# A change to a kernel

A Trainium2 kernel in Tile. Each change is traced through the code before it is run; then its result is given, and at the end why.

## The reference

~~~python
import jax, jax.numpy as jnp
from jax import lax
import numpy as np
D_MODEL = 2048
BATCH = 1
SEQ = 512
DEPTH = 1
CHUNK = 64
HEAD_DIM = 128
N_HEADS_SB = 8
N_HEADS_FOX = 8
W_SB = N_HEADS_SB * HEAD_DIM
W_FOX = N_HEADS_FOX * HEAD_DIM
MIX_WIDTH = W_SB + W_FOX
IN_COLS = 3 * W_SB + 3 * W_FOX + N_HEADS_FOX
D_FF = 4 * D_MODEL
Q_BLOCK = 128
EPS = 1e-6
kernel_name = "hybrid_stickbreaking_fox_block"
def rmsnorm(x, g):
    xf = x.astype(jnp.float32)
    var = jnp.mean(xf * xf, axis=-1, keepdims=True)
    return (xf * lax.rsqrt(var + EPS) * g.astype(jnp.float32)).astype(x.dtype)
def head_rmsnorm(o, g):
    of = o.astype(jnp.float32)
    of = of * lax.rsqrt(jnp.mean(of * of, axis=-1, keepdims=True) + EPS)
    b, h, s, d = o.shape
    of = jnp.transpose(of, (0, 2, 1, 3)).reshape(b, s, h * d)
    return (of * g.astype(jnp.float32)).astype(o.dtype)
def split_heads(t, n_heads):
    b, s, _ = t.shape
    return jnp.transpose(t.reshape(b, s, n_heads, HEAD_DIM), (0, 2, 1, 3))
def stick_breaking_attention(q, k, v):
    seq = q.shape[2]
    scale = HEAD_DIM ** -0.5
    outs = []
    for i in range(seq // Q_BLOCK):
        end = (i + 1) * Q_BLOCK
        qb = q[:, :, i * Q_BLOCK:end]
        kb = k[:, :, :end]
        vb = v[:, :, :end]
        z = jnp.einsum('bhqd,bhkd->bhqk', qb, kb).astype(jnp.float32) * scale
        t_pos = i * Q_BLOCK + jnp.arange(Q_BLOCK)
        s_pos = jnp.arange(end)
        causal = s_pos[None, :] < t_pos[:, None]
        log_beta = jax.nn.log_sigmoid(z)
        log_keep = jnp.where(causal, jax.nn.log_sigmoid(-z), 0.0)
        rest = lax.cumsum(log_keep, axis=3, reverse=True) - log_keep
        a = jnp.where(causal, jnp.exp(log_beta + rest), 0.0)
        outs.append(jnp.einsum('bhqk,bhkd->bhqd', a.astype(v.dtype), vb))
    return jnp.concatenate(outs, axis=2)
def forgetting_attention(q, k, v, log_f):
    seq = q.shape[2]
    scale = HEAD_DIM ** -0.5
    c = lax.cumsum(log_f.astype(jnp.float32), axis=2)
    outs = []
    for i in range(seq // Q_BLOCK):
        end = (i + 1) * Q_BLOCK
        qb = q[:, :, i * Q_BLOCK:end]
        kb = k[:, :, :end]
        vb = v[:, :, :end]
        z = jnp.einsum('bhqd,bhkd->bhqk', qb, kb).astype(jnp.float32) * scale
        z = z + c[:, :, i * Q_BLOCK:end, None] - c[:, :, None, :end]
        t_pos = i * Q_BLOCK + jnp.arange(Q_BLOCK)
        s_pos = jnp.arange(end)
        causal = s_pos[None, :] <= t_pos[:, None]
        p = jax.nn.softmax(jnp.where(causal, z, -jnp.inf), axis=-1)
        outs.append(jnp.einsum('bhqk,bhkd->bhqd', p.astype(v.dtype), vb))
    return jnp.concatenate(outs, axis=2)
def setup_inputs(seed: int = 0) -> dict:
    key = jax.random.key(seed)
    ks = jax.random.split(key, 12)
    f32 = jnp.float32
    x = jax.random.normal(ks[0], (BATCH, SEQ, D_MODEL), f32)
    g_attn = 1.0 + 0.05 * jax.random.normal(ks[1], (DEPTH, D_MODEL), f32)
    w_in = jax.random.normal(ks[2], (DEPTH, D_MODEL, IN_COLS), f32) * D_MODEL ** -0.5
    b_f = jax.random.uniform(ks[3], (DEPTH, N_HEADS_FOX), f32, 1.0, 4.0)
    g_out_sb = 1.0 + 0.05 * jax.random.normal(ks[4], (DEPTH, W_SB), f32)
    g_out_fox = 1.0 + 0.05 * jax.random.normal(ks[5], (DEPTH, W_FOX), f32)
    w_out = jax.random.normal(ks[6], (DEPTH, MIX_WIDTH, D_MODEL), f32) * MIX_WIDTH ** -0.5
    g_mlp = 1.0 + 0.05 * jax.random.normal(ks[7], (DEPTH, D_MODEL), f32)
    w_up = jax.random.normal(ks[8], (DEPTH, D_MODEL, D_FF), f32) * D_MODEL ** -0.5
    w_down = jax.random.normal(ks[9], (DEPTH, D_FF, D_MODEL), f32) * D_FF ** -0.5
    g_final = 1.0 + 0.05 * jax.random.normal(ks[10], (D_MODEL,), f32)
    return {"x": x, "g_attn": g_attn, "w_in": w_in, "b_f": b_f,
            "g_out_sb": g_out_sb, "g_out_fox": g_out_fox, "w_out": w_out,
            "g_mlp": g_mlp, "w_up": w_up, "w_down": w_down, "g_final": g_final}
def reference(x, g_attn, w_in, b_f, g_out_sb, g_out_fox, w_out, g_mlp, w_up, w_down, g_final):
    o0 = 3 * W_SB
    o1 = o0 + 3 * W_FOX
    for l in range(DEPTH):
        h = rmsnorm(x, g_attn[l])
        proj = jnp.einsum('bsd,de->bse', h, w_in[l])
        qa = split_heads(proj[..., 0:W_SB], N_HEADS_SB)
        ka = split_heads(proj[..., W_SB:2 * W_SB], N_HEADS_SB)
        va = split_heads(proj[..., 2 * W_SB:o0], N_HEADS_SB)
        qf = split_heads(proj[..., o0:o0 + W_FOX], N_HEADS_FOX)
        kf = split_heads(proj[..., o0 + W_FOX:o0 + 2 * W_FOX], N_HEADS_FOX)
        vf = split_heads(proj[..., o0 + 2 * W_FOX:o1], N_HEADS_FOX)
        f_logit = proj[..., o1:].astype(jnp.float32) + b_f[l].astype(jnp.float32)
        log_f = jnp.transpose(jax.nn.log_sigmoid(f_logit), (0, 2, 1))
        o_sb = stick_breaking_attention(qa, ka, va)
        o_fox = forgetting_attention(qf, kf, vf, log_f)
        mixed = jnp.concatenate([head_rmsnorm(o_sb, g_out_sb[l]),
                                 head_rmsnorm(o_fox, g_out_fox[l])], axis=-1)
        x = x + jnp.einsum('bse,ed->bsd', mixed, w_out[l])
        h2 = rmsnorm(x, g_mlp[l])
        u = jax.nn.relu(jnp.einsum('bsd,df->bsf', h2, w_up[l]))
        x = x + jnp.einsum('bsf,fd->bsd', u * u, w_down[l])
    return rmsnorm(x, g_final)
_drawn_inputs = setup_inputs
def setup_inputs(seed=0):
    import zlib
    import numpy as np
    out = dict(_drawn_inputs(seed))
    spreads = {}
    factors = {}
    for name, (base, spread) in spreads.items():
        noise = np.random.default_rng([zlib.crc32(name.encode()), seed]).standard_normal(out[name].shape)
        drawn = base * np.exp(spread * noise) if base else spread * noise
        out[name] = __import__('jax').numpy.asarray(drawn.astype(out[name].dtype))
    for name, factor in factors.items():
        out[name] = (out[name] * factor).astype(out[name].dtype)
    return out
~~~

## The kernel

This version passes the check below. Parts that the changes do not touch are left out, as marked.

~~~python
from contextlib import ExitStack
import concourse.bass as bass
import concourse.tile as tile
from concourse import mybir
from concourse._compat import with_exitstack
from concourse.masks import make_identity
F32 = mybir.dt.float32
F32R = mybir.dt.float32r
AF = mybir.ActivationFunctionType
ALU = mybir.AluOpType
PSUM = bass.MemoryType.PSUM
P = 128
NT = 512
TB = NT // P
D = 2048
KC = D // P
NH = 8
# ... lines 18 to 21 left out
WSB = NH * P
O1 = 6 * WSB
NU = DFF // P // 2
NV = 3 * P
# ... lines 26 to 28 left out
def block_kernel(ctx, tc, x, g_attn, w_in, b_f, g_out_sb, g_out_fox, w_out, g_mlp, w_up, w_down, g_final, y):
    nc = tc.nc
    pe, act, dve, pool, sp = nc.tensor, nc.scalar, nc.vector, nc.gpsimd, nc.sync
# ... lines 32 to 34 left out
    cp = ctx.enter_context(tc.tile_pool(name="const", bufs=1))
# ... lines 36 to 42 left out
    def split(hi, lo, src, scale=None):
# ... lines 44 to 51 left out
    def hi_lo(n):
        turn[0] += 1
        i = turn[0] % (3 + len(more_parts))
        if i >= 3:
            return [w[:, :n] for w in more_parts[i - 3]()]
        return [wp.tile([P, 2 * NT], F32R, tag=f"w{c}", name=f"w{c}")[:, :n] for c in "hl"]
    def mm3(out, sh, sl, mh, ml, first, last):
        pe.matmul(out, sh, mh, start=first, stop=False, skip_group_check=True)
        pe.matmul(out, sh, ml, start=False, stop=False, skip_group_check=True)
        return pe.matmul(out, sl, mh, start=False, stop=last, skip_group_check=True)
    def rsqrt(out, v, a, b):
        act.activation(a, v, AF.Ln)
        act.activation(a, a, AF.Exp, scale=-0.5)
# ... lines 65 to 89 left out
    sums = cp.tile([P, TB, 4], F32, name="ss1")
    ss1, last_sum, before_last = sums[:, :, :2], sums[:, 0, 2:3], sums[:, 1, 2:3]
# ... lines 92 to 101 left out
    form1 = ctx.enter_context(tc.tile_pool(name="form1", bufs=1, reuse_waits="tile"))
    h4 = [[form1.tile([P, 4, NT], F32R, tag=EARLY[2 * i + j], name=f"h{c}{i}") for j, c in enumerate("HL")] for i in range(KC // 4)]
    hH, hL = ([h4[k // 4][c][:, k % 4, :] for k in range(KC)] for c in range(2))
# ... lines 105 to 107 left out
    K8 = KC // 2
# ... lines 109 to 113 left out
        def at(self, t, f, *args):
            self.jobs.append((t, len(self.jobs), f, args))
# ... lines 116 to 118 left out
    class Piece:
        def __init__(self, src, a, b):
            self.src, self.a, self.b = src, a, b
        def load(self):
            self.raw = wp.tile([P, self.a, self.b], F32, tag="wraw", name="wraw")
            sp.dma_start(self.raw, self.src)
        def source(self):
            return self.raw
        def cast(self):
            self.hi, self.lo = (w.rearrange("p (a b) -> p a b", a=self.a) for w in hi_lo(self.a * self.b))
            act.copy(self.hi, self.source())
        def low(self):
            lows[0] = dve.tensor_tensor(self.lo, self.source(), self.hi.bitcast(F32), op=ALU.subtract)
        def plan(self, plan, load, cast, low):
            plan.at(load, self.load)
            plan.at(cast, self.cast)
            plan.at(low, self.low)
            return self
    def q_piece(i, which, half):
        h = order[i]
        c0 = (o0 if h >= NH else 0) + h % NH * P + which * WSB
# ... lines 140 to 151 stand in the diff
        x12, f5 = (vf.tile([P, K8, 2 * P], F32, tag=f"e{i}", name=name) for i, name in ((1, "x12"), (2, "f5")))
        def bank(c):
            return vps["xyz".index(c)].tile([P, 2, NT], F32, tag=c, name=f"v{c}")
        def vtile(i):
            return vq[min(i, 1)].tile([P, K8, NV], F32, tag=f"q{i}", name=f"q{i}")
        def stored(i):
            return vq[0].tile([P, 2, NV], F32, tag=f"s{i}", name=f"s{i}")
        vrows = w_in.rearrange("(s a p) c -> s p a c", s=2, p=P)
        xr_cm = tc.tile_pool(name="xr", bufs=1, side="right", reuse_waits="tile")
        xr = xr_cm.__enter__()
        xt = [xr.tile([P, 2, TB, NT], F32, name=f"x{c}") for c in "ab"]
        plan = Plan()
        def x_block(k):
            c = k // 4
            return xt[c % 2][:, c // 2]
        def load_x(k, n):
# ... lines 168 to 179 stand in the diff
            act.mul(hH[k], turned[k], g_in[:, k:k + 1])
        def x_low(k):
            dve.scalar_tensor_tensor(hL[k], turned[k], g_in[:, k:k + 1], hH[k].bitcast(F32), op0=ALU.mult, op1=ALU.subtract)
        def x_more(k):
            dve.tensor_scalar(x1[:, :, k, :], turned[k].rearrange("p (s n) -> p s n", s=2), g_in[:, k:k + 1], None, op0=ALU.mult)
        def x_right(k):
# ... lines 186 to 206 stand in the diff
                a, b = (hH[j], piece.hi) if part == "hh" else (hH[j], piece.lo) if part == "hl" else (hL[j], piece.hi)
                pe.matmul(first_ps[t][:, :m], a[:, ts], b[:, i, :], start=j == 0 and part == "hh", stop=False, skip_group_check=True)
        def first_values(j, piece, i, half):
            for t in (2 * half, 2 * half + 1):
                ts = slice(t * P, (t + 1) * P)
                mm3(first_ps[t][:, :m], hH[j][:, ts], hL[j][:, ts], piece.hi[:, i, :], piece.lo[:, i, :], j == 0, j == KC - 1)
        seq = [j for k in range(K8) for j in (k, k + K8)]
        t0, step = 6.5, 1.93
        mm_at = {j: t0 + step * n for n, j in enumerate(seq)}
        pieces = {}
        for j in (0, K8, 1, K8 + 1):
            pieces[j] = Piece(w_rows[j % K8][:, j // K8:j // K8 + 1, c0:c0 + m], 1, m), 0
        for k in range(2, K8):
# ... lines 220 to 227 stand in the diff
            t, j = mm_at[k], k + K8
            for jj, dt in ((k, 0.0), (j, step)):
                if k == 0:
                    for part, wait in zip(("hh", "hl", "lh"), (0.0, 0.6, 1.1)):
                        plan.at(t + dt + wait, first_part, jj, *pieces[jj], part)
                    continue
                for half in range(2):
                    plan.at(t + dt + 0.74 * half, first_values, jj, *pieces[jj], half)
# ... lines 236 to 242 stand in the diff
                w9 = pieces[9][0]
                jobs = [(-1.9, turn_x, k), (-1.85, w.cast), (-1.8, x_high, k), (-1.6, w.low), (-1.5, x_low, k), (-0.75, x_more, k),
                        (-0.8, turn_x, j), (-0.4, w9.cast), (-0.3, x_high, j), (0.3, w9.low), (0.4, x_right, j), (0.85, x_low, j), (1.6, x_sum, j)]
            else:
                dt = mm_at[k - 1] - t
                jobs = [(-2.95, turn_x, k), (-2.2, x_high, k), (-1.5, x_low, k), (-0.75, x_more, k),
                        (-1.02, turn_x, j), (-0.3, x_high, j), (0.4, x_right, j), (0.85, x_low, j), (1.6, x_sum, j),
                        (dt - 1.5, w.cast), (dt - 0.05, w.low)]
                if k > 3:
                    jobs.append((-14.0, w.load))
            for dt, f, *args in jobs:
# ... lines 254 to 268 stand in the diff
        def load_rows():
            i = 0
            for r in (g[0].rearrange("(h p) -> h p", p=P) for g in (g_mlp, g_out_sb, g_out_fox)):
                sp.dma_start(rows_[i:i + r.shape[0], :], r)
                i += r.shape[0]
            sp.dma_start(bf, b_f.to_broadcast([P, NH]))
        def take_rows():
# ... lines 276 to 290 stand in the diff
            if i == 0:
                first_v[0] = wp.tile([P, TB, 2 * P], F32, tag="wraw", name="v0")
            act.copy(first_v[0][:, 2 * i:2 * i + 2], ps[:, :, :2 * P])
# ... lines 294 to 301 stand in the diff
                self.a, self.b, self.first = 2, NV, first
# ... lines 303 to 308 stand in the diff
                dve.tensor_tensor(out, u, v, op=ALU.subtract)
            def left(self, k):
                p = self.p
                if p in (1, 2, 4):
                    i, j = {1: (0, 0), 2: (1, 0), 4: (1, 1)}[p]
                    return [h[k + i * K8][:, j * 2 * P:(j + 1) * 2 * P] for h in (hH, hL)]
                return [h[:, k, :] for h in S[p]]
            def multiply(self):
                ps = self.T[0]
                for t in range(2):
                    ts = slice(t * P, (t + 1) * P)
                    for i in range(2):
                        k = self.a0 + i
                        lh, ll = self.left(k)
                        mm3(ps[:, t, :NV], lh[:, ts], ll[:, ts], self.hi[:, i, :], self.lo[:, i, :],
# ... lines 324 to 345 stand in the diff
        PLACES = {5: (3, 4), 6: (5, 6), 7: (1, 2)}
        f3 = []
        def last_sum_of_x(a):
            f = wp.tile([P, 4, 2 * P], F32, tag="wraw", name="f3")
            dve.tensor_tensor(f, x12[:, a], x11[:, a], op=ALU.subtract)
            f3.append(f)
        def form_tiles(p):
            if p == 3:
                t_ = vf.tile([P, 2, K8, 2 * P], F32R, tag="e0", name="s3")
# ... lines 355 to 365 left out
        def make_left(p, high, low):
            for i in range(2):
                plan.at(TV + high[i], form_high, p, i)
                plan.at(TV + low[i], form_low, p, i)
        keep = {}
        def saved(name, tile_, T, t0):
# ... lines 372 to 374 left out
        def added(name, T, t0, group, j):
            out = keep[name]
            for i in range(2):
                dve.scalar_tensor_tensor(out[:, i, :], T[0][:, i, :NV], r1s[0][:, t0 + i:t0 + i + 1], out[:, i, :], op0=ALU.mult, op1=ALU.add)
            sp.dma_start(vd[group][:, t0:t0 + 2, j * NV:(j + 1) * NV], out)
        r1s = [None]
        r1_ab = [cp.tile([P, TB], F32, name=f"r1{c}") for c in "vab"]
        def r1_begin():
# ... lines 383 to 388 stand in the diff
            v, a, b = r1_ab
            dve.scalar_tensor_tensor(b, a, -0.5, v, op0=ALU.mult, op1=ALU.mult)
# ... lines 391 to 450 stand in the diff
    up_cm = tc.tile_pool(name="u", bufs=1, side="right", reuse_waits="tile")
    up = up_cm.__enter__()
    with tc.tile_pool(name="att", bufs=1, side="right", reuse_waits="tile") as at, \
            tc.tile_pool(name="attp", bufs=1, space=PSUM, reuse_waits="tile") as atp:
# ... lines 455 to 459 left out
        rb = at.tile([P, NT], F32, name="rb")
        cq = at.tile([P, TB, NH], F32, name="cq")
# ... lines 462 to 468 stand in the diff
        pool.affine_select(out=tri, in_=tri, compare_op=ALU.is_gt, fill=1.0, base=0, pattern=[[-1, P]], channel_multiplier=1)
        one = at.tile([P, P], F32, tag="ul5", name="one")
        pool.memset(one, 1.0)
        def widen_r1():
            w = now["rw"] = at.tile([P, NT], F32, tag="uh4", name="rw")
            for t in range(TB):
                dve.tensor_copy(w[:, t * P:(t + 1) * P], r1[:, t:t + 1].to_broadcast([P, P]))
        def turn_r1():
            now["rb"] = atp.tile([P, NT], F32, tag="o", name="trb")
            for t in range(TB):
                pe.transpose(now["rb"][:, t * P:(t + 1) * P], now["rw"][:, t * P:(t + 1) * P], ident)
        def gates_1():
# ... lines 481 to 484 left out
        def gates_2():
# ... lines 486 to 490 left out
        def gates_3():
# ... lines 492 to 496 left out
        def gates_4():
            act.copy(cq, now["cps"][:, :, :NH])
            dve.tensor_tensor(cq, cq, now["cps"][:, :, NH:], op=ALU.add)
        def gates_5():
            cT = now["cT"] = atp.tile([P, NT], F32, tag="o", name="cT")
            for t in range(TB):
                pe.transpose(cT[:NH, t * P:(t + 1) * P], cq[:, t, :], ident)
        def gates_6():
# ... lines 505 to 516 stand in the diff
            if which:
                dve.tensor_tensor(f, ps, rb, op=ALU.mult)
            else:
                dve.scalar_tensor_tensor(f, ps, SCALE, rb, op0=ALU.mult, op1=ALU.mult)
        def high_u(i, which):
            u_of[i, which] = u_tile(i % 2 * 2 + which)
            act.copy(u_of[i, which][0], now["qf"])
        def low_u(i, which):
            hi, lo = u_of[i, which]
# ... lines 526 to 528 left out
        def load_v(n):
            group, i = [(0, 0), (1, 0), (1, 1), (1, 2), (2, 0), (2, 1), (2, 2)][n]
            now["vr"] = at.tile([P, TB, 2 * P], F32, tag="vr", name="vr")
# ... lines 532 to 546 left out
        def rows(w):
# ... lines 548 to 552 left out
        class Head:
# ... lines 554 to 563 left out
            def plan_sb(self, plan, t):
# ... lines 565 to 568 left out
                def soft():
                    act.activation(self.w, self.w, AF.Exp, scale=-1.0)
                    act.activation(self.w, self.w, AF.Ln, bias=1.0)
                def maxed():
# ... lines 573 to 583 left out
            def plan_fox(self, plan, t):
                h = self.h - NH
                def load():
                    self.cb = at.tile([P, NT], F32, tag="ul5", name="cb")
                    sp.dma_start(self.cb, ckd[h:h + 1, :].to_broadcast([P, NT]))
# ... lines 589 to 593 left out
                def maxed():
# ... lines 595 to 599 left out
                def soft():
                    for i, r in enumerate(rows(self.w)):
                        act.activation(r, r, AF.Exp, bias=self.mx[:, i:i + 1], accum_out=self.l[:, i:i + 1])
                def scale():
# ... lines 604 to 610 stand in the diff
                pt = self.pt = atp.tile([P, 1536], F32, tag="s", name="pt")
                for j in range(TB):
# ... lines 613 to 624 left out
            def product(self):
                v, hs = v_of[self.i // 2], slice(self.i % 2 * P, (self.i % 2 + 1) * P)
                if self.i == 2 * NH - 1:
                    oq = atp.tile([P, 1536], F32, tag="s", name="oq")
                    self.o, self.q = oq[:, :NT], oq[:, NT:2 * NT]
                else:
                    self.o, self.q = atp.tile([P, NT], F32, tag="o", name="o"), None
                for j in range(TB):
                    n = NT - j * P
                    js = slice(OFF_T[j], OFF_T[j] + n)
                    last_heads[0] = mm3(self.o[:, j * P:], v[0][:, j, hs], v[1][:, j, hs], self.ph[:, js], self.pl[:, js], j == 0, j == TB - 1)
# ... lines 636 to 668 left out
        class WeightSums:
            def __init__(self, m, ds, place):
                self.m, self.ds, self.place, self.n = m, ds, place, len(ds) * NT
            def load(self, sides=(0, 1)):
                if 0 in sides:
                    self.b = self.place()
                    self.q = [self.b[:, i] for i in range(4)]
                for s in sides:
                    src = w_out[(2 * self.m + s) * P:(2 * self.m + s + 1) * P].rearrange("p (j c) -> p j c", j=2)
                    sp.dma_start(self.b[:, 2 * s:2 * s + 2], src[:, :, self.ds[0] * NT:self.ds[0] * NT + self.n])
            def high(self, i):
                self.both = at.tile([P, 2, NT], F32R, tag="thi", name="tboth")
                act.copy(self.both[:, 0], self.q[(0, 2)[i]][:, :NT])
            def low(self, i):
                dve.tensor_tensor(self.both[:, 1], self.q[(0, 2)[i]][:, :NT], self.both[:, 0].bitcast(F32), op=ALU.subtract)
                sp.dma_start(wraws[i][:, self.m // 2, :, self.m % 2], self.both.bitcast(F32))
            def sum(self, i):
                out, u, v = ((0, 1, 0), (1, 3, 1), (3, 3, 0), (2, 2, 3))[i]
                dve.tensor_tensor(self.q[out], self.q[u], self.q[v], op=ALU.subtract)
            def high_6(self):
                self.hi = at.tile([P, 2, NT], F32R, tag="thi", name="thi")[:, 0]
                act.copy(self.hi, self.q[3][:, :NT])
            def low_6(self):
                t2 = self.q[3][:, :NT]
                dve.tensor_tensor(t2.bitcast(F32R), t2, self.hi.bitcast(F32), op=ALU.subtract)
                sp.dma_start(whigh[:, self.m // 2, self.m % 2], self.hi.bitcast(F32))
            def store(self, q0=0, q1=4):
                sp.dma_start(wsums[:, self.m // 2, q0:q1, self.ds[0]:self.ds[0] + len(self.ds), self.m % 2],
# ... lines 697 to 706 stand in the diff
            t = TPER * n
            w = WeightSums(m, (d,), lambda: at.tile([P, 2, 1280], F32, tag="ws", name="ws")
                           .rearrange("p a b -> p (a b)")[:, :4 * NT].rearrange("p (q n) -> p q n", q=4))
            jobs = [(17.6 if n == 8 else 8.3, w.load)]
# ... lines 711 to 715 left out
            else:
                at_ = (23.7, 24.4, 25.1, TPER + 2.4) if n > 8 else [TPER + dt for dt in (2.4, 3.1, 6.4, 7.1)]
# ... lines 718 to 722 left out
                banks = [accs[1].tile([P, NT], F32, tag="acc", name="accv") for _ in range(2)]
# ... lines 724 to 734 left out
        TRI, TPER = 0.681, 27.05
        heads = [Head(i) for i in range(2 * NH)]
        T0 = 0.0
        begin_ = [T0 - 21.8] + [T0 + 0.0 + TPER * n for n in range(2 * NH)]
        for n in range(2 * NH + 1):
            t = TPER * n
            i_s, i_o = n - 1, n - 2
# ... lines 742 to 762 stand in the diff
            else:
                pieces = []
                for a in range(4):
                    c = v_columns(order[2 * NH - 2])
                    k0 = 4 * a
                    w = Piece(w_in[k0 * P:(k0 + 4) * P, c:c + 2 * P].rearrange("(a p) c -> p a c", p=P), 4, 2 * P)
                    cast, low = ((-11.7, -6.9), (0.3, 3.3), (9.0, 10.0), (13.0, 14.5))[a]
# ... lines 770 to 800 left out
        for i, dt in ((2 * NH - 2, 1.0), (2 * NH - 1, 3.0)):
            H = heads[i]
            plan.at(t_end + dt, H.product)
            plan.at(t_end + dt + 2.0, H.square)
            plan.at(t_end + dt + 3.7, H.square_low)
# ... lines 806 to 813 stand in the diff
        for m in range(4, NH):
            half(m, 0, 2 * m - 1)
            half(m, 1, 2 * m)
# ... lines 817 to 819 left out
    for cm in acc_cms[::-1]:
        cm.__exit__(None, None, None)
    form2 = ctx.enter_context(tc.tile_pool(name="form2", bufs=1, reuse_waits="tile"))
    class form:
        @staticmethod
        def tile(*args, tag, **kwargs):
            return (form1 if tag in EARLY else form2).tile(*args, tag=tag, **kwargs)
# ... lines 827 to 829 left out
    F = {p: [None, None] for p in A_ORDER}
    def f_parts(p, a):
        t_ = F[p][a // 2 % 2]
# ... lines 833 to 836 left out
    sm = ctx.enter_context(tc.tile_pool(name="sm", bufs=2, reuse_waits="tile"))
    xp_cm = tc.tile_pool(name="xp", bufs=1, reuse_waits="tile")
    xp = xp_cm.__enter__()
    ops, turns = ExitStack(), ExitStack()
    trp = turns.enter_context(tc.tile_pool(name="tr1", bufs=2, space=PSUM, side="right", reuse_waits="tile"))
# ... lines 842 to 868 left out
        def load(self, i, a=slice(0, KC // 2)):
            if a.start == 0:
                self.raw = rw.tile([P, KC // 2, 2 * P], F32, tag="rw", name="wu")
                self.b.append([self.raw[:, :, j * P:(j + 1) * P] for j in range(2)])
            sp.dma_start(self.raw[:, a], self.rows[i][:, a])
# ... lines 874 to 914 left out
        def product(self, p):
            ins = self.multiply(p, self.parts(p))
            self.finish(p)
            return ins
# ... lines 919 to 979 left out
    aps, bps, cps = (ops.enter_context(tc.tile_pool(name=f"{c}ps", bufs=1, space=PSUM, reuse_waits="tile")) for c in "abc")
    A, B, C = (q.tile([P, 2, NT], F32, name=f"acco{c}") for c, q in zip("abc", (aps, bps, cps)))
    A, B = (A, B), (B, A)
# ... lines 983 to 988 left out
        t_ = pool_.tile([P, 2, 2 * NT], F32R, tag=tag, name="wx")
        return [t_[:, 0], t_[:, 1]]
    px_cm = tc.tile_pool(name="px", bufs=1, reuse_waits="tile")
    px = px_cm.__enter__()
    def out_piece(p, db, m0):
        hi, lo = (w.rearrange("p (a b) -> p a b", a=2) for w in hi_lo(2 * NT))
# ... lines 995 to 1003 left out
        ps = {2: B[db], 5: C, 3: C}.get(p, A[db])
# ... lines 1005 to 1029 left out
        q, ps = {1: ((0, 0), A[db]), 5: ((1, 1), C), 6: ((0, 1), A[db]), 2: ((0, 0), B[db]), 7: ((1, 1), A[db]),
                 3: ((0, 1), C), 4: ((1, 0), A[db])}[p]
# ... lines 1032 to 1035 left out
        x_ = quarter[t0, j]
# ... lines 1037 to 1039 left out
            tr = trp.tile([P, 2, 2 * P], F32, tag="tr", name="tr1")
# ... lines 1041 to 1050 left out
        t0, n, x_ = squares.pop(0)
# ... lines 1052 to 1058 left out
    for db in range(2):
# ... lines 1060 to 1083 left out
        for i, p in enumerate(G_ORDER):
# ... lines 1085 to 1099 left out
            if db == 0 and p == 5:
# ... lines 1101 to 1103 left out
                rw = ctx.enter_context(tc.tile_pool(name="rw", bufs=5, side="right", reuse_waits="tile"))
# ... lines 1105 to 1134 left out
    ups_cm = tc.tile_pool(name="ups", bufs=2, space=PSUM, reuse_waits="tile")
# ... lines 1136 to 1213 left out
        ps = M1[db] if p == 1 else dps.tile([P, 2, NT], F32, tag="dps", name="accd")
# ... lines 1215 to 1262 left out
    hx = ctx.enter_context(tc.tile_pool(name="hx", bufs=1, reuse_waits="tile"))
    more_parts.append(lambda: parts_at(hx, "hx"))
    sg_cm = tc.tile_pool(name="sg", bufs=1, reuse_waits="tile")
    sg.append(sg_cm.__enter__())
    turns.close()
    mps_cm = tc.tile_pool(name="mps", bufs=1, space=PSUM, side="right", reuse_waits="tile")
# ... lines 1269 to 1291 left out
        if w is not None and k not in srcs and k not in rooms:
# ... lines 1293 to 1295 left out
        if w is not None and k not in rooms:
# ... lines 1297 to 1300 left out
        if w is not None and k in srcs:
# ... lines 1302 to 1354 left out
    mps2_cm = tc.tile_pool(name="mps2", bufs=1, space=PSUM, side="right", reuse_waits="tile")
    mps2 = mps2_cm.__enter__()
    M1.append(mps2.tile([P, 2, NT], F32, tag="m1", name="m1_1"))
    dps_cm = tc.tile_pool(name="dps", bufs=2, space=PSUM, reuse_waits="tile")
# ... lines 1359 to 1379 left out
    pieces = [(p, db) for db in range(2) for p in (2, 3, 7, 4)]
# ... lines 1381 to 1387 left out
    with tc.manual_schedule(engines={pe.engine, act.engine, dve.engine}):
        for k in range(-4, len(down)):
# ... lines 1390 to 1417 left out
            if g == 2 and spare is None:
                sg_cm.__exit__(None, None, None)
                spare = ctx.enter_context(tc.tile_pool(name="spare", bufs=1, reuse_waits="tile"))
# ... lines 1421 to 1451 left out
        for ps, cols in zip(banks, parts):
# ... lines 1453 to 1457 left out
        for j, (ps, cols) in enumerate(zip(banks, parts)):
# ... lines 1459 to 1481 left out
        act.activation(a, a, AF.Exp, scale=-0.5)
# ... lines 1483 to 1539 left out
    for cm in (dps_cm, mps2_cm, mps_cm):
# ... lines 1541 to 1550 left out
    arrays, args = {}, []
# ... lines 1552 to 1563 left out
~~~

## The check

Each version is built for the chip and then run in the instruction-level simulator with its race detector on. The run must end, and the outputs must be finite and agree with the reference within bounds. A version can fail by a data race, a semaphore race, a deadlock, NaN or inf, wrong values, a read of memory that it has not written, or a refusal by the build. The simulator fills memory that was never written with NaN and refuses most reads of bytes that still belong to an earlier tile. Tile gives a tile its slot at its first write; tiles of one tag take their slots in the order in which the code first writes them, while other ready work may be reordered; a deadlock over slots is found when the kernel is built.

## Change 1, to the kernel above

~~~diff
--- before.py
+++ after.py
@@ -140,12 +140,26 @@
         return Piece(w_in[half * K8 * P:(half + 1) * K8 * P, c0:c0 + P].rearrange("(a p) c -> p a c", p=P), K8, P)
     manual = tc.manual_schedule(engines={pe.engine, act.engine, dve.engine, sp.engine})
     manual.__enter__()
-    first_piece = q_piece(0, 0, 0)
+    acc_cms = [tc.tile_pool(name="acca", bufs=2, space=PSUM, reuse_waits="tile")]
+    accs = [acc_cms[0].__enter__()]
+    acc_turn = [0]
+    class acc:
+        @staticmethod
+        def tile(*args, **kwargs):
+            acc_turn[0] += 1
+            return accs[1 - acc_turn[0] % 2].tile(*args, **kwargs)
+    ps_of = {}
+    def project(i, which, piece, half, k0, k1):
+        if half == 0 and k0 == 0:
+            ps_of[i, which] = acc.tile([P, NT], F32, tag="acc", name="accq")
+        for a in range(k0, k1):
+            k = half * K8 + a
+            mm3(ps_of[i, which], piece.hi[:, a, :], piece.lo[:, a, :], hH[k], hL[k], k == 0, k == KC - 1)
+    first_pieces = [q_piece(0, which, half) for which, half in ((0, 0), (0, 1), (1, 0))]
     with ExitStack() as stage:
         vf = stage.enter_context(tc.tile_pool(name="vf", bufs=1, reuse_waits="tile"))
         vq = [stage.enter_context(tc.tile_pool(name="vq0", bufs=1, side="right", reuse_waits="tile"))]
         vps = [stage.enter_context(tc.tile_pool(name=f"v{c}", bufs=1, space=PSUM, reuse_waits="tile")) for c in "xyz"]
-        trp = stage.enter_context(tc.tile_pool(name="tr0", bufs=2, space=PSUM, reuse_waits="tile"))
         HALVES = slice(0, 4), slice(4, 8)
         x1 = vf.tile([P, 2, K8, 2 * P], F32, tag="e0", name="x1")
         x11, x21 = x1[:, 0], x1[:, 1]
@@ -168,12 +182,12 @@
             i = k % 4
             sp.dma_start(x_block(k)[:, :, i * P:(i + n) * P], xq[:, :, k * P:(k + n) * P])
         def columns(out, v, n):
-            ps = trp.tile([P, NT], F32, tag="tr", name="trg")
+            ps = accs[0].tile([P, NT], F32, tag="acc", name="trg")
             pe.transpose(ps[:, :n], v, ident[:n, :n])
             dve.tensor_copy(out, ps[:, :n])
         turned = {}
         def turn_x(k):
-            ps = turned[k] = trp.tile([P, NT], F32, tag="tr", name="tr")
+            ps = turned[k] = accs[0].tile([P, NT], F32, tag="acc", name="tr")
             for t in range(TB):
                 pe.transpose(ps[:, t * P:(t + 1) * P], x_block(k)[:, t, k % 4 * P:(k % 4 + 1) * P], ident)
         def x_high(k):
@@ -186,21 +200,23 @@
             act.mul(x12[:, k - K8, :], turned[k][:, :2 * P], g_in[:, k:k + 1])
         def x_sum(k):
             dve.scalar_tensor_tensor(f5[:, k - K8, :], turned[k][:, 2 * P:], g_in[:, k:k + 1], x21[:, k - K8, :], op0=ALU.mult, op1=ALU.add)
-        def square_x(half, t):
+        def square_x(half, t, out=None):
             x_ = xt[half][:, :, t, :]
-            act.activation(x_, x_, AF.Square, accum_out=ss1[:, t, half:half + 1])
+            act.activation(x_ if out is None else out, x_, AF.Square, accum_out=ss1[:, t, half:half + 1])
         Y, Z = bank("y"), bank("z")
         first_ps = [Y[:, 0], Y[:, 1], Z[:, 0], Z[:, 1]]
         w_rows = w_in.rearrange("(s a p) c -> a p s c", s=2, p=P)
         c0, m = v_columns(order[0]), 2 * P + NH
         w_of = {}
-        still = f5[:, K8 - 1, :P]
         idle_ps = bank("x")
+        still = hi_lo(2 * P)[0]
         def settle():
-            dve.memset(still, 0.0)
+            zero = f5[:, 0, :]
+            dve.memset(zero, 0.0)
+            dve.tensor_copy(still, zero)
         def keep_busy(n):
             for _ in range(n):
-                pe.matmul(idle_ps[:, 0, :P // 2], still, still[:, :P // 2], start=True, stop=True)
+                pe.matmul(idle_ps[:, 0, :2 * P], still[:, :P], still, start=True, stop=True)
         def first_part(j, piece, i, part):
             for t in range(TB):
                 ts = slice(t * P, (t + 1) * P)
@@ -220,8 +236,8 @@
             w = Piece(w_rows[k][:, :, c0:c0 + m], 2, m)
             pieces[k], pieces[k + K8] = (w, 0), (w, 1)
         begin = [(load_x, 0, 1), (pieces[0][0].load,), (load_x, 8, 2), (pieces[8][0].load,), (load_x, 1, 1),
-                 (pieces[1][0].load,), (pieces[9][0].load,), (load_x, 2, 2), (load_x, 10, 2), (pieces[2][0].load,), (pieces[3][0].load,),
-                 (load_x, 4, 4), (load_x, 12, 4)]
+                 (pieces[1][0].load,), (load_x, 2, 2), (pieces[9][0].load,), (load_x, 10, 2), (pieces[2][0].load,),
+                 (load_x, 4, 4), (pieces[3][0].load,), (load_x, 12, 4)]
         for i, (f, *args) in enumerate(begin):
             plan.at(-50 + i, f, *args)
         for k in range(K8):
@@ -236,7 +252,7 @@
             w = pieces[k][0]
             if k == 0:
                 w8 = pieces[8][0]
-                jobs = [(-64.5, keep_busy, 13), (-5.0, turn_x, k), (-4.9, keep_busy, 3), (-4.1, w.cast), (-4.0, x_high, k),
+                jobs = [(-64.5, keep_busy, 9), (-5.0, turn_x, k), (-4.9, keep_busy, 3), (-4.1, w.cast), (-4.0, x_high, k),
                         (-3.9, w.low), (-3.5, x_low, k), (-3.3, x_more, k), (0.1, turn_x, j), (0.2, w8.cast), (0.25, x_high, j),
                         (0.3, w8.low), (0.4, x_low, j), (0.6, x_sum, j), (0.85, x_right, j)]
             elif k == 1:
@@ -254,15 +270,26 @@
                 plan.at(t + dt, f, *args)
         plan.at(-60, settle)
         plan.at(-55, columns, g_in, g_rows, KC)
-        for t in range(TB):
-            plan.at(mm_at[4 + t] + 0.8, square_x, 0, t)
+        for i in range(TB + 1):
+            plan.at(mm_at[2 + i] + 0.8, square_x, i // TB, i % TB, idle_ps)
         quads = {1: {}, 2: {}}
-        def load_quadrant(group, name, i):
-            t_ = quads[group][name] = vtile(i)
+        early_11 = []
+        def load_rows_of(t_, group, name, a, b=None):
             s, j = int(name[0]) - 1, int(name[1]) - 1
             c0 = v_columns(order[2 if group == 1 else 8]) + j * NV
-            for a in range(0, K8, 2):
-                sp.dma_start(t_[:, a:a + 2], vrows[s][:, a:a + 2, c0:c0 + NV])
+            b = a if b is None else b
+            sp.dma_start(t_[:, b:b + 2], vrows[s][:, a:a + 2, c0:c0 + NV])
+        def load_quadrant(group, name, i, rows=range(0, K8, 2)):
+            if rows[0] == 0:
+                quads[group][name] = vtile(i)
+            for a in rows:
+                load_rows_of(quads[group][name], group, name, a)
+        def load_early():
+            for half in range(2):
+                early_11.append(vf.tile([P, 4, NV], F32, tag=f"e{5 + half}", name="early"))
+                for a in range(0, 4, 2):
+                    load_rows_of(early_11[half], 1, "11", 4 * half + a, a)
+        plan.at(mm_at[6] + 0.5, load_early)
         plan.at(mm_at[5], load_quadrant, 1, "21", 0)
         TV = mm_at[KC - 1] + step - 0.2
         rows_ = xr.tile([KC + 2 * NH, P], F32, name="rows")
@@ -276,15 +303,15 @@
             columns(g_rest, rows_, KC + 2 * NH)
             dve.tensor_scalar(g_rest[:, KC:], g_rest[:, KC:], -0.5 / P, None, op0=ALU.mult)
         plan.at(mm_at[5] + 0.5, load_rows)
-        plan.at(TV + 0.6, take_rows)
+        plan.at(TV + 3.05, take_rows)
         def sums_of_x(p, a):
             out, u, v = {7: (x21, x11, x21), 6: (x11, f5, x11)}[p]
             dve.tensor_tensor(out[:, a], u[:, a], v[:, a], op=ALU.subtract)
         plan.at(mm_at[5] + 2.0, sums_of_x, 7, HALVES[0])
         plan.at(mm_at[6] + 2.0, sums_of_x, 6, HALVES[0])
-        plan.at(TV + 0.9, sums_of_x, 7, HALVES[1])
-        for t in range(TB):
-            plan.at(TV - 2.4 + (0, 1.8, 3.6, 5.6)[t], square_x, 1, t)
+        plan.at(TV + 0.8, sums_of_x, 7, HALVES[1])
+        for t in range(1, TB):
+            plan.at(TV + (0, -1.0, 1.0, 3.2)[t], square_x, 1, t)
         S = {}
         first_v = [None]
         def copy_first(i, ps):
@@ -294,8 +321,8 @@
             act.copy(gates[:, 2 * i:2 * i + 2], ps[:, :, 2 * P:m])
             if i == 1:
                 sp.dma_start(vd[0], first_v[0])
-        plan.at(TV + 4.3, copy_first, 0, Y)
-        plan.at(TV + 6.5, copy_first, 1, Z)
+        plan.at(TV + 5.1, copy_first, 0, Y)
+        plan.at(TV + 7.8, copy_first, 1, Z)
         class Product(Piece):
             def __init__(self, p, group, a, T, first):
                 self.p, self.a0, self.T, self.group = p, a, T, group
@@ -303,6 +330,8 @@
                 self.names = {1: ("11",), 2: ("21",), 3: ("22",), 5: ("11", "12", "11"), 6: ("11", "22", "11"),
                               4: ("21", "21", "11"), 7: ("12", "22", "12")}[p]
             def source(self):
+                if self.p == 1 and self.group == 1:
+                    return early_11[self.a0 // 4][:, self.a0 % 4:self.a0 % 4 + 2]
                 return quads[self.group][self.names[0]][:, self.a0:self.a0 + 2]
             def sum(self):
                 out, u, v = (quads[self.group][n][:, self.a0:self.a0 + 4] for n in self.names)
@@ -324,22 +353,32 @@
                             self.first and k == 0, k == K8 - 1)
         def new_bank(T, c):
             T[0] = bank(c)
-        TP = 8.45
-        def product(p, group, T, t, new=None, leads=(6.4, 4.2, 2.6)):
+        TP, TQ = 8.45, 5.45
+        STARTS = {1: {2: 0, 1: TP, 5: 2 * TP, 6: 3 * TP + TQ, 4: 4 * TP + 2 * TQ, 7: 5 * TP + 2 * TQ, 3: 6 * TP + 2 * TQ}}
+        END = 7 * TP + 2 * TQ
+        STARTS[2] = {p: END + i * TP for i, p in enumerate((2, 1, 5, 6, 4, 7, 3))}
+        TE = TV + END + 7 * TP
+        QA, QB = 3 * TP, 4 * TP + TQ
+        CASTS = {2: (-3.2, -2.4, 0.1, 2.2), 1: (4.25, 6.4, 8.5, 10.6), 5: (12.65, 14.8, 16.9, 19.0), 6: (23.2, 25.35, 30.8, 32.9),
+                 4: (37.2, 39.3, 44.7, 46.8), 7: (48.9, 51.0, 53.1, 55.2), 3: (57.3, 59.4, 61.6, 63.7)}
+        LOWS = {2: (-1.9, -1.0, 2.0, 4.2), 1: (5.5, 7.25, 9.3, 12.0), 5: (14.15, 16.9, 19.0, 20.0), 6: (26.2, 27.2, 32.3, 34.5),
+                4: (38.4, 42.2, 46.1, 47.6), 7: (50.3, 52.6, 54.0, 56.2), 3: (58.2, 60.3, 62.5, 65.8)}
+        SUMS = {5: (10.25, 15.1), 6: (20.95, 28.1), 4: (35.4, 39.3), 7: (44.4, 48.6)}
+        def product(p, group, T, new=None, leads=(6.4, 4.2, 2.6)):
+            t = TV + STARTS[group][p]
             if new is not None:
                 plan.at(t - 0.01, new_bank, T, new)
             for n, a in enumerate(range(0, K8, 2)):
                 w = Product(p, group, a, T, new is not None)
                 tm = t + TP / 4 * n
-                if len(w.names) > 1 and a % 4 == 0:
-                    plan.at(tm - leads[0], w.sum)
-                if group == 1 and p == 2:
-                    plan.at(t + (-3.3, -1.5, 0.3, 2.3)[n], w.cast)
-                    plan.at(t + (-1.5, -0.3, 2.2, 4.0)[n], w.low)
-                elif group == 1 and p == 1:
-                    plan.at(t + (-3.35, -1.25, 0.85, 2.95)[n], w.cast)
-                    plan.at(t + (-2.45, -0.15, 1.95, 4.15)[n], w.low)
+                if group == 1:
+                    if len(w.names) > 1 and a % 4 == 0:
+                        plan.at(TV + SUMS[p][a // 4], w.sum)
+                    plan.at(TV + CASTS[p][n], w.cast)
+                    plan.at(TV + LOWS[p][n], w.low)
                 else:
+                    if len(w.names) > 1 and a % 4 == 0:
+                        plan.at(tm - leads[0], w.sum)
                     plan.at(tm - leads[1], w.cast)
                     plan.at(tm - leads[2], w.low)
                 plan.at(tm, w.multiply)
@@ -383,6 +422,8 @@
             v, a, b = r1_ab
             dve.tensor_reduce(v, ss1, axis=mybir.AxisListType.X, op=ALU.add)
             dve.tensor_scalar(v, v, 1.0 / D, EPS, op0=ALU.mult, op1=ALU.add)
+        def r1_power():
+            v, a, b = r1_ab
             act.activation(a, v, AF.Ln)
             act.activation(a, a, AF.Exp, scale=-0.5)
         def take_r1():
@@ -391,60 +432,61 @@
             dve.tensor_tensor(b, b, a, op=ALU.mult)
             dve.scalar_tensor_tensor(v, b, 1.5, a, op0=ALU.add, op1=ALU.mult)
             r1s[0] = v
-        plan.at(TV + 5.0, r1_begin)
-        plan.at(TV + 7.5, take_r1)
-        plan.at(TV + 2.5, sums_of_x, 6, HALVES[1])
+        plan.at(TV + 5.2, r1_begin)
+        plan.at(TV + 7.3, r1_power)
+        plan.at(TV + 8.3, take_r1)
+        plan.at(TV + 3.0, sums_of_x, 6, HALVES[1])
         for i in range(2):
-            plan.at(TV + (3.1, 25.9)[i], last_sum_of_x, HALVES[i])
+            plan.at(TV + (31.1, 33.3)[i], last_sum_of_x, HALVES[i])
         def third():
             return wp.tile([P, 2, NV], F32, tag="wraw", name="s2")
         def open_quads():
             xr_cm.__exit__(None, None, None)
             vq.append(stage.enter_context(tc.tile_pool(name="vq1", bufs=1, side="right", reuse_waits="tile")))
-            for name, i in (("11", 1), ("12", 2), ("22", 3)):
-                load_quadrant(1, name, i)
+            for half in (range(0, 4, 2), range(4, K8, 2)):
+                load_quadrant(1, "11", 1, half)
+                load_quadrant(1, "12", 2, half)
+            load_quadrant(1, "22", 3)
         plan.at(TV + 3.6, open_quads)
         for group in (1, 2):
-            t = TV + 7 * TP * (group - 1)
+            at_ = {p: TV + t for p, t in STARTS[group].items()}
+            end = TV + (END if group == 1 else END + 7 * TP)
+            one = group == 1
             T = {c: [None] for c in "xyz"}
             X4 = [None]
-            product(2, group, T["x"], t, "x", (6.9, 4.3, 2.4) if group == 2 else (0, 0, 0))
-            plan.at(t + TP + (5.0 if group == 1 else 0.6), saved, "11", lambda: stored(0), T["x"], 0)
-            product(1, group, T["y"], t + TP, "y")
-            plan.at(t + 2 * TP + (4.6 if group == 1 else 0.6), added, "11", T["y"], 0, group, 0)
-            product(5, group, T["z"], t + 2 * TP, "z")
-            plan.at(t + 3 * TP + 0.6, saved, "22", lambda: stored(1), T["z"], 2)
-            product(6, group, T["y"], t + 3 * TP)
-            plan.at(t + 4 * TP + 0.6, saved, "12", lambda: stored(0), T["y"], 0)
-            product(4, group, X4, t + 4 * TP, "x")
-            product(7, group, T["y"], t + 5 * TP)
-            plan.at(t + 6 * TP + 0.5, added, "22", T["y"], 2, group, 1)
-            plan.at(t + 6 * TP + 0.5, saved, "21", third, T["y"], 2)
-            plan.at(t + 6 * TP + 1.9, added, "21", X4, 2, group, 0)
-            product(3, group, T["z"], t + 6 * TP)
-            plan.at(t + 7 * TP + 0.6, added, "12", T["z"], 0, group, 1)
-            if group == 1:
-                make_left(5, (8.0, 10.2), (9.2, 11.8))
-                make_left(6, (12.5, 18.5), (16.2, 20.0))
-                make_left(7, (28.4, 31.5), (30.0, 33.2))
-                make_left(3, (40.0, 44.0), (42.2, 46.0))
-                plan.at(t + 5 * TP - 1.0, load_quadrant, 2, "21", 0)
-                plan.at(t + 5 * TP - 0.9, load_quadrant, 2, "11", 1)
-                plan.at(t + 6 * TP - 1.0, load_quadrant, 2, "12", 2)
-                plan.at(t + 7 * TP - 1.0, load_quadrant, 2, "22", 3)
-        first_piece.plan(plan, TV + 13 * TP, TV + 14 * TP - 3.5, TV + 14 * TP - 1.5)
+            product(2, group, T["x"], "x", (6.9, 4.3, 2.4))
+            plan.at(TV + 13.5 if one else at_[1] + 0.6, saved, "11", lambda: stored(0), T["x"], 0)
+            product(1, group, T["y"], "y")
+            plan.at(TV + 23.8 if one else at_[5] + 0.6, added, "11", T["y"], 0, group, 0)
+            product(5, group, T["z"], "z")
+            plan.at(TV + 26.2 if one else at_[6] + 0.6, saved, "22", lambda: stored(1), T["z"], 2)
+            product(6, group, T["y"])
+            plan.at(TV + 40.1 if one else at_[4] + 0.6, saved, "12", lambda: stored(0), T["y"], 0)
+            product(4, group, X4, "x")
+            product(7, group, T["y"])
+            plan.at(TV + 63.0 if one else at_[3] + 0.5, added, "22", T["y"], 2, group, 1)
+            plan.at(TV + 62.5 if one else at_[3] + 0.5, saved, "21", third, T["y"], 2)
+            plan.at(TV + 64.0 if one else at_[3] + 1.9, added, "21", X4, 2, group, 0)
+            product(3, group, T["z"])
+            plan.at(end + 0.6, added, "12", T["z"], 0, group, 1)
+        make_left(5, (9.3, 11.5), (12.95, 17.8))
+        make_left(6, (15.6, 17.8), (25.0, 29.9))
+        make_left(7, (38.0, 41.3), (41.0, 43.2))
+        make_left(3, (45.6, 47.7), (52.8, 55.0))
+        for piece, load, cast, low in zip(first_pieces, (5.9, 6.0, END + 6 * TP), (21.1, 35.0, END + 7 * TP - 3.5), (22.55, 37.15, END + 7 * TP - 1.5)):
+            piece.plan(plan, TV + load, TV + cast, TV + low)
+        plan.at(TV + QA, project, 0, 0, first_pieces[0], 0, 0, K8)
+        plan.at(TV + QB, project, 0, 0, first_pieces[1], 1, 0, K8)
+        plan.at(TV + 51.2, load_quadrant, 2, "21", 0)
+        plan.at(TV + 51.3, load_quadrant, 2, "11", 1)
+        plan.at(TV + 60.5, load_quadrant, 2, "12", 2)
+        plan.at(TV + END - 1.0, load_quadrant, 2, "22", 3)
         plan.run()
     manual.__exit__(None, None, None)
     manual = tc.manual_schedule(engines={pe.engine, act.engine, dve.engine})
     manual.__enter__()
-    acc_cms = [tc.tile_pool(name=f"acc{c}", bufs=2, space=PSUM, reuse_waits="tile") for c in "ab"]
-    accs = [cm.__enter__() for cm in acc_cms]
-    acc_turn = [0]
-    class acc:
-        @staticmethod
-        def tile(*args, **kwargs):
-            acc_turn[0] += 1
-            return accs[1 - acc_turn[0] % 2].tile(*args, **kwargs)
+    acc_cms.append(tc.tile_pool(name="accb", bufs=2, space=PSUM, reuse_waits="tile"))
+    accs.append(acc_cms[1].__enter__())
     mixp_cm = tc.tile_pool(name="mix", bufs=1, side="right", reuse_waits="tile")
     mixp = mixp_cm.__enter__()
     mixed = mixp.tile([P, 2 * NH, NT], F32, name="mixed")
@@ -462,7 +504,7 @@
         lf = at.tile([P, TB, 2 * NH], F32R, name="lf")
         fe = at.tile([P, TB, NH], F32, name="fe")
         r1, fl = r1s[0], gates
-        u_of, v_of, ps_of, now = {}, {}, {}, {}
+        u_of, v_of, now = {}, {}, {}
         plan = Plan()
         tri = at.tile([P, P], F32, tag="uh5", name="tri")
         pool.memset(tri, 0.0)
@@ -505,12 +547,6 @@
             ckT = at.tile([NH, NT], F32, tag="ul4", name="ckT")
             act.mul(ckT, now["cT"][:NH, :], -1.0)
             sp.dma_start(ckd, ckT)
-        def project(i, which, piece, half, k0, k1):
-            if half == 0 and k0 == 0:
-                ps_of[i, which] = acc.tile([P, NT], F32, tag="acc", name="accq")
-            for a in range(k0, k1):
-                k = half * K8 + a
-                mm3(ps_of[i, which], piece.hi[:, a, :], piece.lo[:, a, :], hH[k], hL[k], k == 0, k == KC - 1)
         def scale_u(i, which):
             f = now["qf"] = at.tile([P, NT], F32, tag="uh4", name="qf")
             ps = ps_of.pop((i, which))
@@ -604,7 +640,7 @@
                     dve.reciprocal(self.l, self.l)
                     for i, r in enumerate(rows(self.w)):
                         dve.tensor_scalar(r, r, self.l[:, i:i + 1], None, op0=ALU.mult)
-                for dt, f in ((-4.0, load), (10.85, start), (14.6, maxed), (16.8, soft), (20.1, scale)):
+                for dt, f in ((-4.0 if self.i else -1.5, load), (10.85, start), (14.6, maxed), (16.8, soft), (20.1, scale)):
                     plan.at(t + dt, f)
             def turn(self):
                 w = self.w
@@ -697,10 +733,14 @@
                              self.b[:, q0:q1].rearrange("p q (d c) -> p q d c", c=NT))
         def whole(m, t):
             w = WeightSums(m, (0, 1), lambda: mixed[:, :NH].rearrange("p (q a) n -> p q (a n)", a=2))
-            for dt, f in ((-15.0 if m else 6.5, lambda: w.load((0,))), (2.7 if m else 6.6, lambda: w.load((1,))),
-                          (21.5, lambda: w.high(0)), (22.3, lambda: w.low(0)), (TPER + 1.75, lambda: w.high(1)),
-                          (TPER + 2.5, lambda: w.low(1)), (TPER + 3.3, lambda: w.sum(0)), (TPER + 6.7, lambda: w.sum(1)), (TPER + 6.8, lambda: w.store(0, 2)),
-                          (TPER + 9.2, lambda: w.sum(2)), (TPER + 17.5, lambda: w.sum(3)),
+            loads, first, second = ((-15.0, 2.7), (21.5, 22.3, TPER + 3.3), (TPER + 1.75, TPER + 2.5, TPER + 6.7)) if m else \
+                ((16.4, 16.5), (TPER + 1.75, TPER + 2.5, TPER + 3.3), (TPER + 5.8, TPER + 6.6, TPER + 7.3))
+            for i in range(2):
+                plan.at(t + loads[i], w.load, (i,))
+            for i, at_ in enumerate((first, second)):
+                for dt, f in zip(at_, (w.high, w.low, w.sum)):
+                    plan.at(t + dt, f, i)
+            for dt, f in ((second[2] + 0.1, lambda: w.store(0, 2)), (TPER + 9.2, lambda: w.sum(2)), (TPER + 17.5, lambda: w.sum(3)),
                           (2 * TPER + 1.75, w.high_6), (2 * TPER + 2.5, w.low_6), (2 * TPER + 2.6, lambda: w.store(2, 4))):
                 plan.at(t + dt, f)
         def half(m, d, n):
@@ -742,21 +782,21 @@
             if n < 2 * NH:
                 pieces = []
                 for a, (which, hf) in enumerate(((0, 0), (0, 1), (1, 0), (1, 1))):
-                    if n + a == 0:
-                        pieces.append(first_piece)
+                    if n == 0 and a < 3:
+                        pieces.append(first_pieces[a])
                         continue
                     cast, low = ((-11.7, -6.9), (0.3, 5.4), (5.6, 10.9), (12.45, 13.95))[a]
                     if n == 1 and a == 0:
                         cast, low = -7.0, -5.0
                     if n == 0:
-                        cast, low = ((0, 0), (0.3, 1.5), (3.0, 5.0), (10.9, 13.0))[a]
+                        cast, low = 16.3, 18.2
                     pieces.append(q_piece(n, which, hf).plan(plan, t + cast - 16, t + cast, t + low))
                 marks = [(0, 0, 1, 0.0), (0, 1, 6, 2.6), (0, 6, 8, 8.4), (1, 0, 8, 9.75), (2, 0, 8, 15.2), (3, 0, 4, 20.6), (3, 4, 8, 24.4)]
                 if n == 0:
-                    marks = [(0, 0, 8, 5.3), (1, 0, 4, 10.7), (1, 4, 8, 13.4), (2, 0, 8, 16.2), (3, 0, 8, 21.6)]
+                    marks = [(2, 0, 2, 16.2), (2, 2, 8, 17.6), (3, 0, 4, 21.6), (3, 4, 8, 24.3)]
                 for a, k0, k1, dt in marks:
                     plan.at(t + dt, project, n, (0, 0, 1, 1)[a], pieces[a], a % 2, k0, k1)
-                for which, dt in ((0, 21.4), (1, TPER + 0.3)):
+                for which, dt in ((0, 21.4 if n else 19.0), (1, TPER + 0.3)):
                     plan.at(t + dt, scale_u, n, which)
                     plan.at(t + dt + 0.75, high_u, n, which)
                     plan.at(t + dt + 1.45, low_u, n, which)
@@ -806,8 +846,8 @@
             plan.at(t_end + dt + 4.5, H.norm_sums)
             plan.at(t_end + dt + 5.0, H.norm_1)
             plan.at(t_end + dt + 6.3, H.norm_2)
-        for dt, f in ((5.4, widen_r1), (6.0, turn_r1), (6.7, lambda: act.copy(rb, now["rb"])), (6.8, gates_1), (8.0, gates_2), (10.8, gates_3),
-                      (12.0, gates_4), (13.4, gates_5), (14.0, gates_6)):
+        for dt, f in ((16.25, widen_r1), (17.0, turn_r1), (17.5, lambda: act.copy(rb, now["rb"])), (17.1, gates_1), (17.9, gates_2), (21.5, gates_3),
+                      (22.0, gates_4), (24.2, gates_5), (24.8, gates_6)):
             plan.at(dt, f)
         for m in range(4):
             whole(m, TPER * 2 * m)
~~~

### Trace

**Step 1. Inventory, in diff order.**
- PSUM pool `acca` (2 banks) opens before the stage and replaces `tr0`. `acc` and `project` move up, and there are three `first_pieces`.
- `columns` and `turn_x` take tag `acc` of `accs[0]`.
- `square_x` gains `out`; five calls write `idle_ps`.
- `still` becomes an F32R `wh` tile from `hi_lo`; `settle` zeroes `f5[:, 0, :]` and copies it.
- The load order in `begin` changes. `load_early` fills vf tags `e5`, `e6`.
- `take_rows`, `sums_of_x`, `square_x`, `copy_first` and the r1 jobs get new times.
- The group 1 schedule becomes the tables `STARTS`, `CASTS`, `LOWS`, `SUMS`, with projections at `QA`, `QB`.
- `accb` opens after the stage.
- Phase 2: fewer pieces at n=0, later gates, a later first `cb` load, `whole` rewritten.

**Step 2. PSUM space.** Stage: `acca` 2 banks, x, y, z 2 each: 8. Phase 2: `acca` 2, `accb` 2, `s` (1536 fp32) 3, `o` 1: 8. Does `acc.tile` index a missing `accs[1]` in the stage? The first call has `acc_turn`=1, so `accs[0]`. The second is `project(0, 1, ...)` at phase 2 time 16.2, after `accs.append`. In the stage `project` creates a tile only for half 0 with k0=0, hence once. Space and index both fit.

**Step 3. `still`.** `settle` is at -60; the first `keep_busy` is at 6.5-64.5 = -58, the second at 1.6. The memset and copy write all 256 columns first. The operands `still[:, :P]` and `still` are F32R written by a copy, and the output has 256 columns in one bank. The unused low tile is never written, so it takes no slot. The piece 0 cast at 2.4 follows the last read. One effect remains: `turn[0]` starts one higher, shifting the rotation over `more_parts` late in the kernel. Those append points are left out, so the shift cannot be checked.

**Step 4. Squares.** `idle_ps` is [P,2,512], and so is `xt[half][:, :, t, :]`. ScalarE writes fp32, which PSUM accepts. The calls for i=0..4 cover half 0 t=0..3 and half 1 t=0; t=1..3 of half 1 follow in place. Thus all eight `ss1` cells are written. Do in-place squares destroy x before its transposes? mm_at[7]=33.52, so the last `turn_x` is at 32.5; TV=37.18, so the first in-place square is at 36.18, behind it. The last `idle_ps` write is at mm_at[6]+0.8=30.46; the new x tile is at TV-0.01. `open_quads` closes xr at TV+3.6, after the last square (3.2) and `take_rows` (3.05). `r1_begin` at 5.2, `r1_power` 7.3 and `take_r1` 8.3 stay ordered, ahead of `saved` at 13.5.

**Step 5. Early copy of "11".** Each half is [P,4,384], 6144 bytes. Row 4*half+a goes to slot a, and `source` reads `early_11[a0 // 4][:, a0 % 4:...]`, which matches. Who else uses `e5`, `e6`? `PLACES[6]`; its highs begin at 15.6 and lows at 25.0. The last early read is the p=1 low at 12.0. The tag is free by then. The separate `q1` copy may therefore be overwritten by the p=5 sum at 10.25.

**Step 6. Quadrant sums, relative to TV.**
- p=5: sums 10.25, 15.1; casts 12.65 and 14.8 (half 0), 16.9 and 19.0 (half 1); lows end at 20.0.
- p=6 overwrites half 0 at 20.95 and half 1 at 28.1, after those lows; its lows end at 34.5.
- p=4 reads 11 at 35.4 and 39.3.
- p=7 sums 12 at 44.4, 48.6, ahead of casts 48.9 and 53.1.
- Group 2 loads: "21" at 51.2 (last p=4 low 47.6), "11" at 51.3, "12" at 60.5 (p=7 low 56.2), "22" at 69.05 (p=3 low 65.8).
Every overwrite follows its last reader.

**Step 7. Can a cast outrun the `wh` slots?** The depth is left out; `turn[0] % (3 + len(more_parts))` suggests three, so test three.
- 2c (0.1) needs piece 7, multiplied by -0.99.
- 6a (23.2) needs 5c (21.1).
- 6c (30.8) needs the first projection (25.35).
- 4a (37.2) needs 6c (35.0); 4c (44.7) needs the second projection (39.25).
- 3d (63.7) needs 3a (61.6).
Lows precede multiplies too: 6a 26.2 before 30.8, projection 22.55 before 25.35, the last p=3 low 65.8 before 67.9. No engine order closes a cycle at depth three.

**Step 8. Accumulation banks.** y: p=1 ends 16.9, `added` reads at 23.8, p=6 accumulates from 30.8 to 39.25, `saved` at 40.1, p=7 from 53.15, reads at 62.5 and 63.0. z: p=5 ends 25.35, `saved` 26.2, p=3 from 61.6, read at END+0.6. x: `saved` 13.5, new tile 44.69, read 64.0, new at 70.04. y and z come from first-value tiles read at 5.1 and 7.8, before 8.44 and 16.89. The projections use a different bank, so their start clears none of these.

**Step 9. Left operands and x forms.** x21 half 1 is formed at 0.8, x11 at 3.0, in the required order. `last_sum_of_x` at 31.1 and 33.3 reads x12 and x11 before p=7 takes e1 at 38.0 and p=3 takes e0 at 45.6. The p=7 low ends at 43.2. For p=5, lows 12.95 and 17.8 precede 16.9 and 21.1. `f3` tiles share `wraw`: at 31.1 the live set is the second q piece plus two f3, which is modest. The form bodies are left out.

**Step 10. Phase 2.** `rb` is copied at 17.5 and first used at 19.0. `rw` on `uh4` is read at 17.0, before `qf` at 19.0. `gates_1` (17.1) now precedes the copy of `trb`; would it take tag `o` too early? Its lines are left out; the printed `cps` use is in `gates_4`, so nothing printed shows a conflict. `cb` for head 0, with t=27.05, loads at 25.55, after `gates_6` at 24.8 writes `ckd`; the old lead would have been 23.05, so the condition is needed and present. Piece 3's low at 18.2 precedes 21.6, and piece 2 is lowered in the stage.

**Step 11. `whole`.** `w.load` receives `(i,)` as sides. For m=0: loads 16.4; sum 0 at TPER+3.3, sum 1 at TPER+7.3, store at 7.4, sum 2 at 9.2. `both` is consumed before the next high. The m=1 load at 39.1 overwrites q0, q1 after the store (34.45) and sum 2 (36.25); its second side at 56.8 follows the store at 56.7.

**Step 12. Forecast.** No printed line yields a fault. The riskiest new access is the early "11" copy on tags that p=6 later takes; the order of low 12.0 before high 15.6 closes it. Residual risk is a slot deadlock from the shifted `turn`, or the unseen `gates_1`. A pass is expected.

Verdict before the run: it passes the check (chance of passing: 80 in 100).

### Result

The version passed the check.

## Why change 1 passed

A near version produced NaN or inf:

~~~text
NonfiniteError: ckd_90 has 65536 nan elements, 100%
~~~

From that version to this one:

~~~diff
--- before.py
+++ after.py
@@ -641,5 +641,5 @@
                     for i, r in enumerate(rows(self.w)):
                         dve.tensor_scalar(r, r, self.l[:, i:i + 1], None, op0=ALU.mult)
-                for dt, f in ((-4.0, load), (10.85, start), (14.6, maxed), (16.8, soft), (20.1, scale)):
+                for dt, f in ((-4.0 if self.i else -1.5, load), (10.85, start), (14.6, maxed), (16.8, soft), (20.1, scale)):
                     plan.at(t + dt, f)
             def turn(self):
~~~

The easiest place to break is the read of `ckd`. `gates_6` writes it with `sp.dma_start(ckd, ckT)`, and the change moves that job from 14.0 to 24.8. `plan_fox` reads it back: `sp.dma_start(self.cb, ckd[h:h + 1, :].to_broadcast([P, NT]))`.

Taking head 0 at 27.05 (its call is among the left-out lines, though `i_s = n - 1` suggests it), the old lead of -4.0 puts the load at 23.05. That was after 14.0 but falls before 24.8. `-4.0 if self.i else -1.5` puts it at 25.55, after the write is issued, so Tile can order the read behind it. Later heads keep -4.0: the next would load at 50.1, also after 24.8.

The near version differs in that line alone and stops with `ckd_90 has 65536 nan elements, 100%`. 65536 is 128 × 512, the size of the broadcast read, so the whole row was still unwritten. The deciding rule comes from the check: never-written memory holds NaN. Tile derives dependencies from the accesses as traced, so a read placed ahead of its first write has no write to wait for. A chip would load whatever the DRAM held (not run).

The trace in hindsight. The forecast was right. Step 10 decided it: load at 25.55, `gates_6` at 24.8, and 23.05 under the old lead, which the near run confirms.

Step 3 is false in "Those append points are left out": one is printed, `more_parts.append(lambda: parts_at(hx, "hx"))`. What is left out is the other append points and most of the code that uses the rotated tiles.

Step 9 is false in "At 31.1 the live set is the second q piece plus two f3": at 31.1 only one f3 exists, since the second is made at 33.3.

Step 7's depth of three was a guess, and the rotation shift in step 3, the form bodies in step 9 and `gates_1` in step 10 rested on left-out lines. The pass settles that none of these fails the check. It does not prove the depth.

To carry over. When a change delays the job that writes a DRAM scratch row, recompute the issue time of every job that reads it back, the first head's early load above all, and confirm each read is traced after the write.
